# Rebalancing the first-MLP weight split between engines and the accumulating DMA, and reordering the opening of the second mixer

A Trainium2 kernel in Tile, reviewed for correctness before it was run.

## The reference

~~~python
import math
import jax, jax.numpy as jnp
from jax import lax
import numpy as np
D_MODEL = 1024
BATCH = 1
SEQ = 256
DEPTH = 2
N_MIXERS = 2
DIFF_HEADS = 8
DIFF_HEAD_DIM = D_MODEL // DIFF_HEADS // 2
MOBA_HEADS = 16
MOBA_HEAD_DIM = D_MODEL // MOBA_HEADS
MOBA_BLOCK = 256
MOBA_TOPK = 3
D_FF = 4 * D_MODEL
Q_BLOCK = 128
MOBA_Q_CHUNK = 32
RMS_EPS = 1e-6
NEG_INF = -1e30
N_DIFF_LAYERS = (DEPTH + N_MIXERS - 1) // N_MIXERS
kernel_name = "diffattn_moba_interleaved_hybrid"
def alibi_slopes(n_heads):
    return np.array([2.0 ** (-8.0 * (h + 1) / n_heads) for h in range(n_heads)], dtype=np.float32)
def lambda_init_fn(layer_idx):
    return 0.8 - 0.6 * math.exp(-0.3 * layer_idx)
def rmsnorm(x, g):
    xf = x.astype(jnp.float32)
    y = xf * lax.rsqrt(jnp.mean(xf * xf, axis=-1, keepdims=True) + RMS_EPS) * g.astype(jnp.float32)
    return y.astype(x.dtype)
def squared_relu_mlp(h, w1, w2):
    return jnp.square(jax.nn.relu(h @ w1)) @ w2
def diff_attention(h, w_in, w_out, lam_params, subln_w, lam_init):
    B, T, _ = h.shape
    H, d = DIFF_HEADS, DIFF_HEAD_DIM
    q, k, v = jnp.split(h @ w_in, 3, axis=-1)
    q = q.reshape(B, T, H, 2, d).transpose(3, 0, 2, 1, 4)
    kf = k.reshape(B, T, H, 2, d).transpose(3, 0, 2, 1, 4).astype(jnp.float32)
    v = v.reshape(B, T, H, 2 * d).transpose(0, 2, 1, 3)
    lf = lam_params.astype(jnp.float32)
    lam = jnp.exp(jnp.sum(lf[0] * lf[1])) - jnp.exp(jnp.sum(lf[2] * lf[3])) + lam_init
    slopes = jnp.asarray(alibi_slopes(H))
    kpos = jnp.arange(T)
    scale = d ** -0.5
    def block(i):
        t0 = i * Q_BLOCK
        qb = lax.dynamic_slice_in_dim(q, t0, Q_BLOCK, axis=3).astype(jnp.float32)
        s = jnp.einsum('mbhqd,mbhkd->mbhqk', qb, kf) * scale
        dist = (t0 + jnp.arange(Q_BLOCK))[:, None] - kpos[None, :]
        bias = -slopes[:, None, None] * dist.astype(jnp.float32)
        s = jnp.where(dist >= 0, s + bias, NEG_INF)
        p = jax.nn.softmax(s, axis=-1)
        a = p[0] - lam * p[1]
        return jnp.einsum('bhqk,bhke->bhqe', a.astype(v.dtype), v)
    o = lax.map(block, jnp.arange(T // Q_BLOCK))
    o = o.transpose(1, 0, 3, 2, 4).reshape(B, T, H, 2 * d)
    o = rmsnorm(o, subln_w) * (1.0 - lam_init)
    return o.reshape(B, T, H * 2 * d) @ w_out
def moba_attention(h, w_in, w_out):
    B, T, _ = h.shape
    H, dh, BLK, QC = MOBA_HEADS, MOBA_HEAD_DIM, MOBA_BLOCK, MOBA_Q_CHUNK
    q, k, v = jnp.split(h @ w_in, 3, axis=-1)
    q = q.reshape(B, T, H, dh).transpose(0, 2, 1, 3)
    k = k.reshape(B, T, H, dh).transpose(0, 2, 1, 3)
    v = v.reshape(B, T, H, dh).transpose(0, 2, 1, 3)
    NB = -(-T // BLK)
    pad = NB * BLK - T
    kp = jnp.pad(k, ((0, 0), (0, 0), (0, pad), (0, 0)))
    vp = jnp.pad(v, ((0, 0), (0, 0), (0, pad), (0, 0)))
    kb = kp.reshape(B, H, NB, BLK, dh)
    vb = vp.reshape(B, H, NB, BLK, dh)
    kmean = jnp.mean(kb.astype(jnp.float32), axis=3)
    K_SEL = min(MOBA_TOPK, NB)
    slopes = jnp.asarray(alibi_slopes(H))
    scale = dh ** -0.5
    bi = jnp.arange(B)[:, None, None, None]
    hi = jnp.arange(H)[None, :, None, None]
    def chunk(c):
        t0 = c * QC
        j = t0 // BLK
        qc = lax.dynamic_slice_in_dim(q, t0, QC, axis=2).astype(jnp.float32)
        qpos = t0 + jnp.arange(QC)
        gate = jnp.einsum('bhqd,bhnd->bhqn', qc, kmean)
        gate = jnp.where(jnp.arange(NB) < j, gate, NEG_INF)
        _, idx = lax.top_k(gate, K_SEL)
        valid = jnp.arange(K_SEL) < j
        s0 = j * BLK
        k_own = lax.dynamic_slice_in_dim(kp, s0, BLK, axis=2).astype(jnp.float32)
        v_own = lax.dynamic_slice_in_dim(vp, s0, BLK, axis=2)
        d_own = (qpos[:, None] - (s0 + jnp.arange(BLK))[None, :]).astype(jnp.float32)
        sc_own = jnp.einsum('bhqd,bhkd->bhqk', qc, k_own) * scale - slopes[:, None, None] * d_own
        sc_own = jnp.where(d_own >= 0, sc_own, NEG_INF)
        k_sel = kb[bi, hi, idx]
        v_sel = vb[bi, hi, idx]
        sel_pos = idx[..., None] * BLK + jnp.arange(BLK)
        d_sel = (qpos[None, None, :, None, None] - sel_pos).astype(jnp.float32)
        sc_sel = (jnp.einsum('bhqd,bhqkld->bhqkl', qc, k_sel.astype(jnp.float32)) * scale
                  - slopes[None, :, None, None, None] * d_sel)
        sc_sel = jnp.where(valid[:, None], sc_sel, NEG_INF)
        sc = jnp.concatenate([sc_own, sc_sel.reshape(B, H, QC, K_SEL * BLK)], axis=-1)
        p = jax.nn.softmax(sc, axis=-1)
        p_own = p[..., :BLK].astype(v.dtype)
        p_sel = p[..., BLK:].reshape(B, H, QC, K_SEL, BLK).astype(v.dtype)
        return (jnp.einsum('bhqk,bhkd->bhqd', p_own, v_own)
                + jnp.einsum('bhqkl,bhqkld->bhqd', p_sel, v_sel))
    o = lax.map(chunk, jnp.arange(T // QC))
    o = o.transpose(1, 0, 3, 2, 4).reshape(B, T, H * dh)
    return o @ w_out
def setup_inputs(seed: int = 0) -> dict:
    key = jax.random.key(seed)
    ks = jax.random.split(key, 10)
    f32 = jnp.float32
    x = jax.random.normal(ks[0], (BATCH, SEQ, D_MODEL), f32)
    attn_norm = 1.0 + 0.02 * jax.random.normal(ks[1], (DEPTH, D_MODEL), f32)
    w_in = jax.random.normal(ks[2], (DEPTH, D_MODEL, 3 * D_MODEL), f32) * D_MODEL ** -0.5
    w_out = jax.random.normal(ks[3], (DEPTH, D_MODEL, D_MODEL), f32) * D_MODEL ** -0.5
    diff_lambda = 0.1 * jax.random.normal(ks[4], (N_DIFF_LAYERS, 4, DIFF_HEAD_DIM), f32)
    diff_subln = 1.0 + 0.02 * jax.random.normal(ks[5], (N_DIFF_LAYERS, 2 * DIFF_HEAD_DIM), f32)
    mlp_norm = 1.0 + 0.02 * jax.random.normal(ks[6], (DEPTH, D_MODEL), f32)
    w_ff1 = jax.random.normal(ks[7], (DEPTH, D_MODEL, D_FF), f32) * D_MODEL ** -0.5
    w_ff2 = jax.random.normal(ks[8], (DEPTH, D_FF, D_MODEL), f32) * D_FF ** -0.5
    final_norm = 1.0 + 0.02 * jax.random.normal(ks[9], (D_MODEL,), f32)
    return {"x": x, "attn_norm": attn_norm, "w_in": w_in, "w_out": w_out,
            "diff_lambda": diff_lambda, "diff_subln": diff_subln, "mlp_norm": mlp_norm,
            "w_ff1": w_ff1, "w_ff2": w_ff2, "final_norm": final_norm}
def reference(x, attn_norm, w_in, w_out, diff_lambda, diff_subln, mlp_norm, w_ff1, w_ff2, final_norm):
    h = x
    for i in range(DEPTH):
        hn = rmsnorm(h, attn_norm[i])
        if i % N_MIXERS == 0:
            li = i // N_MIXERS
            m = diff_attention(hn, w_in[i], w_out[i], diff_lambda[li], diff_subln[li], lambda_init_fn(i))
        else:
            m = moba_attention(hn, w_in[i], w_out[i])
        h = h + m
        h = h + squared_relu_mlp(rmsnorm(h, mlp_norm[i]), w_ff1[i], w_ff2[i])
    return rmsnorm(h, final_norm)
_drawn_inputs = setup_inputs
def setup_inputs(seed=0):
    import zlib
    import numpy as np
    out = dict(_drawn_inputs(seed))
    spreads = {}
    factors = {'diff_lambda': 5.625, 'diff_subln': 3.4, 'final_norm': 8.005, 'mlp_norm': 4.487}
    for name, (base, spread) in spreads.items():
        noise = np.random.default_rng([zlib.crc32(name.encode()), seed]).standard_normal(out[name].shape)
        drawn = base * np.exp(spread * noise) if base else spread * noise
        out[name] = __import__('jax').numpy.asarray(drawn.astype(out[name].dtype))
    for name, factor in factors.items():
        out[name] = (out[name] * factor).astype(out[name].dtype)
    return out
~~~

## The kernel before

This version passed the check below.

~~~python
import math
from contextlib import ExitStack
import concourse.bass as bass
import concourse.tile as tile
from concourse import mybir
from concourse.masks import make_identity
from concourse._compat import with_exitstack
F32 = mybir.dt.float32
F32R = mybir.dt.float32r
AF = mybir.ActivationFunctionType
ALU = mybir.AluOpType
P = 128
D = 1024
T = 256
NT = T // P
KC = D // P
FF = 4096
NPAIR = 8
HD = 64
EPS = 1e-6
BIG = 1e33
RING = 2048
LOOK = 3
PIECE = 1024
WARM = 12
LATER = 150
SOONER = 100
OWN = 3
@with_exitstack
def kernel_body(
    ctx: ExitStack,
    tc: tile.TileContext,
    x: bass.AP,
    attn_norm: bass.AP,
    w_in: bass.AP,
    w_out: bass.AP,
    diff_lambda: bass.AP,
    diff_subln: bass.AP,
    mlp_norm: bass.AP,
    w_ff1: bass.AP,
    w_ff2: bass.AP,
    final_norm: bass.AP,
    out: bass.AP,
):
    nc = tc.nc
    lam_init = 0.8 - 0.6 * math.exp(0.0)
    const = ctx.enter_context(tc.tile_pool(name="const", bufs=1))
    wraw = ctx.enter_context(tc.tile_pool(name="wraw", bufs=4))
    wsp = ctx.enter_context(tc.tile_pool(name="wsp", bufs=5))
    work = ctx.enter_context(tc.tile_pool(name="work", bufs=2))
    phase = {}
    def enter(name):
        leave()
        phase["ctx"] = tc.tile_pool(name=name, bufs=2)
        phase["pool"] = phase["ctx"].__enter__()
    def leave():
        if "ctx" in phase:
            phase.pop("ctx").__exit__(None, None, None)
    def ptile(*a, **k):
        return phase["pool"].tile(*a, **k)
    psum = ctx.enter_context(tc.tile_pool(name="psum", bufs=2, space=bass.MemoryType.PSUM))
    xs = const.tile([P, NT, D], F32, name="xs")
    x_v = x[0].rearrange("(t p) d -> p t d", p=P)
    grow0 = const.tile([KC, P], F32, name="grow0")
    NV = 3 * KC + 1
    grow = const.tile([NV, P], F32, name="grow")
    enter("mix0")
    lamt = ptile([1, 4, HD], F32, tag="on", name="lamt", bufs=3)
    def load_small():
        for k, src in enumerate((mlp_norm[0], attn_norm[1], mlp_norm[1])):
            nc.gpsimd.dma_start(grow[k * KC:(k + 1) * KC], src.rearrange("(a b) -> a b", b=P))
        nc.gpsimd.dma_start(grow[3 * KC:], diff_subln)
        nc.gpsimd.dma_start(lamt, diff_lambda[0][None])
    units = []
    def unit(shape, pieces):
        units.append(dict(shape=shape, pieces=pieces))
        return len(units) - 1
    U = {}
    for i in range(2):
        qkv = w_in[i].rearrange("(kc d) c -> d kc c", d=P)
        wo = w_out[i].rearrange("(h e) d -> e h d", e=P)
        f1 = w_ff1[i].rearrange("(kc d) f -> d kc f", d=P)
        f2 = w_ff2[i].rearrange("(f p) d -> p f d", p=P)
        def qk_unit(h):
            U[i, "qk", h] = unit([P, 2, KC, P], [
                ((slice(None), s, slice(a, a + n)), qkv[:, a:a + n, s * D + h * P: s * D + (h + 1) * P])
                for s in range(2) for n in ((KC, 4)[i == 0 and h == 0],) for a in range(0, KC, n)])
        def v_unit(g):
            for a in range(2):
                U[i, "v", g, a] = unit([P, 4, 512], [
                    ((slice(None),), qkv[:, 4 * a:4 * a + 4, 2 * D + g * 512: 2 * D + (g + 1) * 512])])
        qk_unit(0)
        v_unit(0)
        for h in range(1, 5):
            qk_unit(h)
        v_unit(1)
        for h in range(5, 8):
            qk_unit(h)
        for n in range(2):
            for a in range(2):
                U[i, "wo", n, a] = unit([P, 4, 512], [
                    ((slice(None),), wo[:, 4 * a:4 * a + 4, n * 512:(n + 1) * 512])])
        def f1_unit(j, a):
            c = j * 512 + a * 256
            U[i, "f1", j, a] = unit([P, KC, 256], [((slice(None),), f1[:, :, c:c + 256])])
            if j:
                units[-1]["how"] = "partly"
        def f2_unit(j, a):
            U[i, "f2", j, a] = unit([P, 2, D], [
                ((slice(None),), f2[:, 4 * j + 2 * a: 4 * j + 2 * a + 2, :])])
            units[-1]["how"] = "sums" if (j, a) != (7, 1) else RING
        for a in range(2):
            f1_unit(0, a)
        for j in range(1, 8):
            for a in range(2):
                f1_unit(j, a)
                f2_unit(j - 1, a)
        for a in range(2):
            f2_unit(7, a)
    def letters(shape):
        return "p a b c -> p (a b c)" if len(shape) == 4 else "p a b -> p (a b)"
    def load(u):
        d = units[u]
        raw = wraw.tile(d["shape"], F32, tag="raw", name=f"raw{u}")
        for where, src in d["pieces"]:
            nc.sync.dma_start(raw[where], src)
        d["raw"] = raw
    def split_tiles(u):
        d = units[u]
        if "hi" not in d:
            d["hi"] = wsp.tile(d["shape"], F32R, tag="hi", name=f"hi{u}")
            d["lo"] = wsp.tile(d["shape"], F32R, tag="lo", name=f"lo{u}")
        return d["raw"], d["hi"], d["lo"]
    def split_piece(u, c, n, eng=nc.vector):
        split_part(*(k.rearrange(letters(units[u]["shape"]))[:, c:c + n] for k in split_tiles(u)), eng)
    def split_sums(u):
        raw, hi, lo = split_tiles(u)
        d = units[u]
        h = D // 2
        d["thi"] = thi = ptile([P, 3, h], F32R, tag="thi", name=f"thi{u}")
        d["tlo"] = tlo = ptile([P, 3, h], F32R, tag="tlo", name=f"tlo{u}")
        ts = ptile([P, 2, h], F32, tag="ts", name=f"ts{u}")
        tt, sub = nc.vector.tensor_tensor, ALU.subtract
        r4 = raw.rearrange("p f (n c) -> p (f n) c", n=2)
        tt(ts, r4[:, 1:2].to_broadcast([P, 2, h]), r4[:, 0:4:3], op=sub)
        split_part(r4[:, 2], thi[:, 0], tlo[:, 0])
        tt(r4[:, 1], r4[:, 3], ts[:, 0], op=sub)
        tt(r4[:, 2], r4[:, 2], r4[:, 1], op=sub)
        split_part(*(k.rearrange("p a b -> p (a b)") for k in (ts, thi[:, 1:], tlo[:, 1:])))
        split_part(*(k.rearrange("p a b -> p (a b)") for k in (raw, hi, lo)))
    def split_partly(u):
        raw, hi, lo = split_tiles(u)
        k = slice(OWN, KC)
        nc.scalar.activation(hi[:, k], raw[:, k], AF.Copy)
        nc.scalar.activation(lo[:, k], hi[:, k].bitcast(F32), AF.Copy, scale=-1.0)
        nc.gpsimd.dma_start(lo[:, k], units[u]["pieces"][0][1][:, k], accum_op=ALU.add)
        split_part(raw[:, :OWN], hi[:, :OWN], lo[:, :OWN])
    def split_part(r, h, l, eng=nc.vector):
        nc.scalar.activation(h, r, AF.Copy)
        eng.tensor_tensor(l, r, h.bitcast(F32), op=ALU.subtract)
    state = dict(loaded=0, done=0, ahead=0)
    def load_until(u):
        while state["loaded"] < min(len(units), u):
            load(state["loaded"])
            state["loaded"] += 1
    def split_until(u):
        with tc.high_priority(offset=-LATER):
            while state["done"] < min(len(units), u):
                u0 = state["done"]
                how = units[u0].get("how")
                if how == "sums":
                    split_sums(u0)
                elif how == "partly":
                    split_partly(u0)
                else:
                    piece = how or PIECE
                    for c in range(0, RING, piece):
                        split_piece(u0, c, piece)
                state["done"] += 1
    def need(*key):
        u = U[key]
        load_until(u + 7)
        split_until(u + 1 + state["ahead"])
        return units[u]["hi"], units[u]["lo"]
    ident = const.tile([P, P], F32, name="ident")
    make_identity(nc, ident)
    half = const.tile([P, 2], F32, name="half")
    nc.gpsimd.memset(half, -0.5)
    disti = ptile([P, 384], F32, tag="bias", name="disti", bufs=4)
    dist = const.tile([P, 384], F32, name="dist")
    nc.gpsimd.iota(disti[:, :P], pattern=[[-1, P]], base=0, channel_multiplier=1,
                   allow_small_or_imprecise_dtypes=True)
    nc.gpsimd.iota(disti[:, P:], pattern=[[-1, T]], base=P, channel_multiplier=1,
                   allow_small_or_imprecise_dtypes=True)
    nc.gpsimd.affine_select(out=dist[:, :P], in_=disti[:, :P], pattern=[[-1, P]], base=0,
                            channel_multiplier=1, compare_op=ALU.is_ge, fill=BIG)
    nc.gpsimd.affine_select(out=dist[:, P:], in_=disti[:, P:], pattern=[[-1, T]], base=P,
                            channel_multiplier=1, compare_op=ALU.is_ge, fill=BIG)
    BANKS = dict(mm=(0, 1), tp=(2, 3), acc=(4, 5, 6, 7))
    turn = dict(mm=0, tp=0, acc=0)
    def bank(n, name):
        return psum.tile([P, 512], F32, tag=f"b{n}", name=name, bufs=1)
    def ps(tag, name, bufs=2):
        n = BANKS[tag][turn[tag] % len(BANKS[tag])]
        turn[tag] += 1
        return bank(n, name)
    mm = nc.tensor.matmul
    gT = const.tile([P, KC + NV], F32, name="gT")
    GS = KC + 3 * KC
    def load_gains():
        t = ps("tp", "gps")
        nc.tensor.transpose(t[:, :NV], grow, ident[:NV, :NV])
        nc.vector.tensor_copy(gT[:, KC:], t[:, :NV])
        nc.vector.tensor_scalar(gT[:, GS:], gT[:, GS:], 1.0 - lam_init, None, op0=ALU.mult)
    nlam = const.tile([P, 1], F32, name="nlam")
    lam_ab = ptile([1, 4, HD], F32, tag="on", name="lampr", bufs=3)
    lam_s = const.tile([1, 4], F32, name="lamsm")
    def lambda_sums():
        nc.vector.memset(lam_ab[:, 2:4], 1.0)
        nc.vector.tensor_tensor(lam_ab[:, 0:2], lamt[:, 0::2], lamt[:, 1::2], op=ALU.mult)
        nc.vector.reduce_sum(lam_s[:, 0:2], lam_ab[:, 0:2], axis=mybir.AxisListType.X)
    def lambda_out():
        nc.scalar.activation(lam_s[:, 2:4], lam_s[:, 0:2], AF.Exp)
        nc.vector.tensor_tensor(lam_s[:, 0:1], lam_s[:, 3:4], lam_s[:, 2:3], op=ALU.subtract)
        nc.vector.tensor_scalar(lam_s[:, 0:1], lam_s[:, 0:1], lam_init, None, op0=ALU.subtract)
        t = ps("tp", "lamps")
        mm(t[:, :1], lam_ab[:, 2:4].rearrange("p a b -> p (a b)"), lam_s[:, 0:1], start=True, stop=True)
        nc.vector.tensor_copy(nlam, t[:, :1])
    xT = {}
    def x_out(xt, kc, src, gcol):
        g = gT[:, gcol: gcol + 1]
        nc.scalar.activation(xt[:, kc, :T], src, AF.Copy, scale=g)
        nc.vector.scalar_tensor_tensor(xt[:, kc, T:], src, g, xt[:, kc, :T].bitcast(F32),
                                       op0=ALU.mult, op1=ALU.subtract)
    def boundary(key, n, gcol):
        if n == 0:
            xT[key] = work.tile([P, KC, 2 * T], F32R, tag="xT", name=f"xT_{key}", bufs=1)
        xt = xT[key]
        t_ps = [ps("tp", f"xtp_{key}_{n}_{j}") for j in range(2)]
        for j in range(2):
            for t in range(NT):
                for c in range(2):
                    kc = n * 4 + c * 2 + j
                    nc.tensor.transpose(t_ps[j][:, c * T + t * P: c * T + (t + 1) * P],
                                        xs[:, t, kc * P:(kc + 1) * P], ident)
        for c in range(2):
            for j in range(2):
                kc = n * 4 + c * 2 + j
                x_out(xt, kc, t_ps[j][:, c * T:(c + 1) * T], gcol + kc)
    def sumsq(key, t, n, parts):
        junk = work.tile([P, 512], F32, tag="junk", name=f"junk_{key}_{t}_{n}", bufs=1)
        nc.scalar.activation(junk, xs[:, t, n * 512:(n + 1) * 512], AF.Square,
                             accum_out=parts[:, t, n:n + 1])
    def new_parts(key):
        return work.tile([P, NT, 2], F32, tag="parts", name=f"parts_{key}")
    def mean_eps(key, parts):
        v = work.tile([P, NT], F32, tag="mv", name=f"mv_{key}")
        nc.vector.tensor_tensor(v, parts[:, :, 0], parts[:, :, 1], op=ALU.add)
        nc.vector.tensor_scalar(v, v, 1.0 / D, EPS, op0=ALU.mult, op1=ALU.add)
        return v
    def rsqrt(key, v):
        r = work.tile([P, NT], F32, tag="rs", name=f"rs_{key}")
        nc.gpsimd.tensor_tensor(r, v, half, op=ALU.pow)
        return r
    def start():
        nc.sync.dma_start(xs[:, 0], x_v[:, 0])
        nc.scalar.dma_start(grow0, attn_norm[0].rearrange("(a b) -> a b", b=P))
        nc.sync.dma_start(xs[:, 1], x_v[:, 1])
        load_until(4)
        load_small()
        load_until(6)
        warm = const.tile([P, 2], F32, name="warm")
        nc.vector.memset(warm, 0.0)
        nc.scalar.activation(warm[:, 1:], warm[:, :1], AF.Exp)
        t_ps = ps("mm", "wps")
        for k in range(WARM):
            nc.tensor.transpose(t_ps[:, :P], ident, ident)
        nc.tensor.transpose(t_ps[:, P:P + KC], grow0, ident[:KC, :KC])
        nc.vector.tensor_copy(gT[:, :KC], t_ps[:, P:P + KC])
        parts = new_parts("x")
        xt = xT[0, "a"] = work.tile([P, KC, 2 * T], F32R, tag="xT", name="xT_0a", bufs=1)
        x_ps = [ps(tag, f"xtp0_{j}", bufs) for j, (tag, bufs) in
                enumerate([("acc", 4)] * 4 + [("tp", 2)] * 2 + [("mm", 2)])]
        x_ps = [t_ps[:, :T] for t_ps in x_ps] + [x_ps[4][:, T:]]
        for t in range(NT):
            for kc in range(KC):
                nc.tensor.transpose(x_ps[kc][:, t * P:(t + 1) * P], xs[:, t, kc * P:(kc + 1) * P], ident)
        for n in range(2):
            sumsq("x", 0, n, parts)
        for kc in range(KC):
            x_out(xt, kc, x_ps[kc], kc)
            if kc in (0, 3):
                split_piece(0, kc // 3 * 512, 512)
            if kc == 6:
                split_piece(0, 1024, 512, nc.gpsimd)
        split_piece(0, 1536, 512, nc.gpsimd)
        for c in range(0, RING, 512):
            split_piece(1, c, 512)
        state["done"] = 2
        for n in range(2):
            sumsq("x", 1, n, parts)
        return parts
    slopes8 = [2.0 ** (-8.0 * (h + 1) / 8) for h in range(8)]
    slopes16 = [2.0 ** (-8.0 * (h + 1) / 16) for h in range(16)]
    def mixer(i, parts):
        R = ptile([P, 2 * T], F32, tag="R", name=f"R{i}", bufs=1)
        S = {}
        def root_r():
            S["r"] = rsqrt(f"a{i}", mean_eps(f"a{i}", parts))
        def scale_r():
            r = S["r"]
            t_ps = ps("tp", f"rps{i}")
            for t in range(NT):
                nc.tensor.transpose(t_ps[:, t * P:(t + 1) * P], r[:, t:t + 1].to_broadcast([P, P]), ident)
            nc.scalar.activation(R[:, :T], t_ps[:, :T], AF.Copy, scale=-HD ** -0.5)
            nc.scalar.activation(R[:, T:], t_ps[:, :T], AF.Copy)
        def qk(h, s, k0, k1, out=True):
            hi, lo = need(i, "qk", h)
            if s == 0 and k0 == 0:
                S["z", h] = ps("mm", f"z{i}_{h}")
            z = S["z", h][:, s * T:(s + 1) * T]
            for kc in range(k0, k1):
                xh, xl = xt[:, kc, :T], xt[:, kc, T:]
                mm(z, hi[:, s, kc], xh, start=s == 0 and kc == 0, stop=False, skip_group_check=True)
                mm(z, hi[:, s, kc], xl, start=False, stop=False, skip_group_check=True)
                mm(z, lo[:, s, kc], xh, start=False, stop=s == 1 and kc == KC - 1, skip_group_check=True)
            if s == 1 and k1 == KC and out:
                qk_out(h)
        def qk_out(h):
            o = ptile([P, 2 * T], F32, tag="qk", name=f"qk{i}_{h}", bufs=4)
            with tc.high_priority(offset=SOONER):
                nc.vector.tensor_tensor(o, S["z", h], R, op=ALU.mult)
            S["qk", h] = o[:, :T], o[:, T:]
        def v(g, a):
            hi, lo = need(i, "v", g, a)
            if a == 0:
                S["vp", g] = [ps("acc", f"v{i}_{g}_{t}", 4) for t in range(NT)]
            for t in range(NT):
                o = S["vp", g][t]
                for c in range(4):
                    kc = 4 * a + c
                    xh, xl = (xt[:, kc, b + t * P: b + (t + 1) * P] for b in (0, T))
                    mm(o, xh, hi[:, c], start=kc == 0, stop=False)
                    mm(o, xh, lo[:, c], start=False, stop=False)
                    mm(o, xl, hi[:, c], start=False, stop=kc == KC - 1)
                if a == 1:
                    vs = ptile([P, 512], F32, tag="vs", name=f"vs{i}_{g}_{t}", bufs=4)
                    nc.scalar.activation(vs, o, AF.Copy, scale=S["r"][:, t:t + 1])
                    S["v", g, t] = vs
        blocks = ((0, slice(0, P)), (1, slice(P, 384)))
        def scores(*hs):
            for h in hs:
                S["sp", h] = [ps("acc", f"s{i}_{h}_{m}", 4) for m in range(2)]
            for h in hs:
                q, k = S["qk", h]
                for t, cols in blocks:
                    for m in range(2):
                        hp = slice(m * HD, (m + 1) * HD)
                        mm(S["sp", h][m][:, cols], q[hp, t * P:(t + 1) * P], k[hp, :(t + 1) * P],
                           start=True, stop=True)
            for h in hs:
                soft(h, h >= 6)
        def soft(h, last):
            sl = [slopes8[h]] * 2 if i == 0 else slopes16[2 * h: 2 * h + 2]
            bias = []
            for m in range(2 if i else 1):
                b = ptile([P, 384], F32, tag="bias", name=f"bias{i}_{h}_{m}", bufs=4)
                nc.gpsimd.tensor_scalar(b, dist, sl[m], 1.0, op0=ALU.mult, op1=ALU.mult)
                bias.append(b)
            mn = ptile([P, 2, 2], F32, tag="mn", name=f"mn{i}_{h}")
            sums = ptile([P, 2, 2], F32, tag="sums", name=f"sums{i}_{h}", bufs=3)
            sp = S["sp", h]
            e = [ptile([P, 384], F32, tag="e", name=f"e{i}_{h}_{m}", bufs=5) for m in range(2)]
            for t, cols in blocks:
                for m in range(2):
                    s = ptile([P, T], F32, tag="s", name=f"sb{i}_{h}_{m}_{t}", bufs=4)
                    s = s[:, :(t + 1) * P]
                    nc.vector.tensor_tensor_reduce(
                        s, sp[m][:, cols], bias[m if i else 0][:, cols], scale=1.0, scalar=3e38,
                        op0=ALU.add, op1=ALU.min, accum_out=mn[:, m, t:t + 1])
                    nc.scalar.activation(e[m][:, cols], s, AF.Exp, bias=mn[:, m, t:t + 1], scale=-1.0,
                                         accum_out=sums[:, m, t:t + 1])
            c = ptile([P, 2, 2], F32, tag="c", name=f"c{i}_{h}", bufs=4)
            if i == 0:
                nc.vector.reciprocal(c[:, 0], sums[:, 1])
                nc.vector.scalar_tensor_tensor(c[:, 0], sums[:, 0], nlam, c[:, 0], op0=ALU.mult, op1=ALU.mult)
                nc.vector.scalar_tensor_tensor(c[:, 1], sums[:, 0], EPS, sums[:, 0], op0=ALU.mult, op1=ALU.mult)
                for t, cols in blocks:
                    nc.vector.scalar_tensor_tensor(e[0][:, cols], e[1][:, cols], c[:, 0, t:t + 1],
                                                   e[0][:, cols], op0=ALU.mult, op1=ALU.add)
                S["a", h], S["c", h] = [e[0]], c[:, 1]
            else:
                nc.vector.reciprocal(c, sums)
                for t, cols in blocks:
                    for m in range(2):
                        eng = nc.vector if last else nc.gpsimd
                        eng.tensor_scalar(e[m][:, cols], e[m][:, cols], c[:, m, t:t + 1], None, op0=ALU.mult)
                S["a", h] = e
        def a2(h):
            S["aT", h] = []
            for m, a in enumerate(S["a", h]):
                t_ps = ps("tp", f"at{i}_{h}_{m}")
                for b in range(3):
                    nc.tensor.transpose(t_ps[:, b * P:(b + 1) * P], a[:, b * P:(b + 1) * P], ident)
                aT = ptile([P, 3, P], F32, tag="aT", name=f"aT{i}_{h}_{m}", bufs=4)
                nc.scalar.activation(aT.rearrange("p a b -> p (a b)"), t_ps[:, :384], AF.Copy)
                S["aT", h].append(aT)
        def o_out(h, src, g):
            oT = ptile([P, 2 * T], F32R, tag="act", name=f"oT{i}_{h}", bufs=8)
            if g is None:
                nc.scalar.activation(oT[:, :T], src, AF.Copy)
                nc.vector.tensor_tensor(oT[:, T:], src, oT[:, :T].bitcast(F32), op=ALU.subtract)
            else:
                nc.scalar.activation(oT[:, :T], src, AF.Copy, scale=g)
                nc.vector.scalar_tensor_tensor(oT[:, T:], src, g, oT[:, :T].bitcast(F32),
                                               op0=ALU.mult, op1=ALU.subtract)
            S["oT", h] = oT
        def a3(*hs):
            O = {h: ps("tp", f"o{i}_{h}") for h in hs}
            if i == 1:
                for h in hs:
                    for kt in range(NT):
                        for m, aT in enumerate(S["aT", h]):
                            vc = slice((h % 4) * P + m * HD, (h % 4) * P + (m + 1) * HD)
                            mm(O[h][m * HD:(m + 1) * HD, kt * P:T], S["v", h // 4, kt][:, vc],
                               aT[:, 2 * kt: 2 + kt].rearrange("p a b -> p (a b)"),
                               start=kt == 0, stop=kt == 1, skip_group_check=True)
                for h in hs:
                    o_out(h, O[h][:, :T], None)
                return
            for h in hs:
                o = O[h]
                aT, = S["aT", h]
                vc = slice((h % 4) * P, (h % 4 + 1) * P)
                for t in range(NT):
                    for kt in range(t + 1):
                        mm(o[:, t * P:(t + 1) * P], aT[:, t + kt], S["v", h // 4, kt][:, vc],
                           start=kt == 0, stop=kt == t)
                on = ptile([P, NT, P], F32, tag="on", name=f"on{i}_{h}", bufs=3)
                sq = ptile([P, NT], F32, tag="sq", name=f"sq{i}_{h}")
                junk = work.tile([P, 512], F32, tag="junk", name=f"sj{i}_{h}", bufs=1)
                for t in range(NT):
                    nc.scalar.activation(junk[:, :P], o[:, t * P:(t + 1) * P], AF.Square,
                                         accum_out=sq[:, t:t + 1])
                v2 = ptile([P, NT], F32, tag="v2", name=f"v2{i}_{h}")
                nc.vector.scalar_tensor_tensor(v2, sq, 1.0 / P, S["c", h], op0=ALU.mult, op1=ALU.add)
                ro = rsqrt(f"o{i}_{h}", v2)
                for t in range(NT):
                    nc.vector.tensor_scalar(on[:, t], o[:, t * P:(t + 1) * P], ro[:, t:t + 1], None, op0=ALU.mult)
                S["on", h] = on
        def a4(h):
            if i == 1:
                return
            t_ps = ps("tp", f"ot{i}_{h}")
            for t in range(NT):
                nc.tensor.transpose(t_ps[:, t * P:(t + 1) * P], S["on", h][:, t], ident)
            with tc.high_priority(offset=SOONER if h in (4, 5) else 0):
                o_out(h, t_ps[:, :T], gT[:, GS:])
        def wo(n, t, *hs):
            if ("wo", n, t) not in S:
                S["wo", n, t] = ps("acc", f"wo{i}_{n}_{t}", 4) if n else ps("mm", f"wo{i}_{n}_{t}")
                S["wocount", n, t] = 0
            o = S["wo", n, t]
            for h in hs:
                hi, lo = need(i, "wo", n, h // 4)
                k = S["wocount", n, t]
                S["wocount", n, t] += 1
                oh, ol = (S["oT", h][:, b + t * P: b + (t + 1) * P] for b in (0, T))
                mm(o, oh, hi[:, h % 4], start=k == 0, stop=False)
                mm(o, oh, lo[:, h % 4], start=False, stop=False)
                mm(o, ol, hi[:, h % 4], start=False, stop=k == NPAIR - 1)
        parts2 = new_parts(f"m{i}")
        def wo_out(n, t):
            xc = xs[:, t, n * 512:(n + 1) * 512]
            nc.vector.tensor_tensor(xc, S["wo", n, t], xc, op=ALU.add)
        if i == 0:
            with tc.manual_schedule():
                parts = start()
                root_r()
                xt = xT[i, "a"]
                qk(0, 0, 0, 8, out=False)
                qk(0, 1, 0, 8, out=False)
                v(0, 0)
                split_until(3)
                lambda_sums()
                scale_r()
                qk_out(0)
                split_until(5)
                v(0, 1)
                lambda_out()
                load_gains()
            state["ahead"] = LOOK
        else:
            xt = xT[i, "a"]
            qk(0, 0, 0, 4); qk(0, 1, 0, 4)
            v(0, 0)
            root_r()
            scale_r()
            qk(0, 0, 4, 8); qk(0, 1, 4, 8)
            v(0, 1)
        with tc.manual_schedule(engines={mybir.EngineType.PE}):
            qk(1, 0, 0, 8); qk(1, 1, 0, 8)
            for p in range(1, 4):
                A, B = 2 * p, 2 * p + 1
                a, b = A - 4, B - 4
                qk(A, 0, 0, 8)
                if i == 1 and p > 1:
                    a2(b)
                scores(A - 2, B - 2)
                if i == 0 and p > 1:
                    a3(b)
                qk(A, 1, 0, 8)
                if p > 1:
                    if i == 0:
                        a4(a)
                    else:
                        a3(a, b)
                qk(B, 0, 0, 8)
                if i == 0:
                    a2(A - 2)
                    if p > 1:
                        a4(b)
                qk(B, 1, 0, 8)
                if p == 2:
                    v(1, 0); v(1, 1)
                if i == 0:
                    a3(A - 2)
                    a2(B - 2)
                else:
                    a2(A - 2)
            def wo0(*hs):
                for h in hs:
                    wo(0, 0, h); wo(0, 1, h)
            if i == 0:
                wo0(0)
                a3(5)
                scores(6, 7)
                wo0(1)
                a4(4)
                wo0(2)
                a4(5)
                wo0(3, 4)
                a2(6)
                wo0(5)
                a3(6)
                a2(7)
                wo(1, 0, 0, 1)
                a3(7)
                wo(1, 0, 2, 3)
                a4(6)
                wo(1, 0, 4, 5)
                a4(7)
            else:
                wo0(0)
                a2(5)
                scores(6, 7)
                wo0(1)
                a3(4, 5)
                wo0(2, 3)
                a2(6)
                wo(1, 0, 0, 1)
                a2(7)
                wo0(4, 5)
                a3(6, 7)
                wo(1, 0, 2, 3, 4, 5)
            wo0(6)
            wo(1, 0, 6)
            wo(1, 1, 0, 1, 2)
            wo(0, 0, 7)
            wo_out(0, 0)
            wo(0, 1, 7)
            wo_out(0, 1)
            for t in range(NT):
                sumsq(f"m{i}", t, 0, parts2)
            wo(1, 0, 7)
            wo_out(1, 0)
            wo(1, 1, 3)
            boundary((i, "m"), 0, (1 + 2 * i) * KC)
            wo(1, 1, 4, 5, 6, 7)
            wo_out(1, 1)
            for t in range(NT):
                sumsq(f"m{i}", t, 1, parts2)
        return parts2
    SEVEN = {1: (0, ("hi", "lo"), (0, 0), 2), 6: (6, ("hi", "lo"), (0, 1), 3), 7: (5, ("thi", "tlo"), 2, 1),
             4: (3, ("hi", "lo"), (1, 0), 4), 2: (2, ("thi", "tlo"), 0, 5), 5: (4, ("thi", "tlo"), 1, 6),
             3: (7, ("hi", "lo"), (1, 1), 7)}
    H = D // 2
    def mlp(i, parts):
        enter(f"mlp{i}")
        xt = xT[i, "m"]
        v = mean_eps(f"m{i}", parts)
        r2 = work.tile([P, NT], F32, tag="r2", name=f"r2_{i}")
        nc.vector.reciprocal(r2, v)
        NP = FF // P // 2
        Z = {}
        G = {}
        def f1(f, k0, k1):
            p = f // 2
            hi, lo = need(i, "f1", p // 2, p % 2)
            c = slice((f % 2) * P, (f % 2 + 1) * P)
            if k0 == 0 and f % 2 == 0:
                Z[p] = bank(int(p == 1), f"f{i}_{p}")
            z = Z[p][:, (f % 2) * T:(f % 2 + 1) * T]
            for kc in range(k0, k1):
                xh, xl = xt[:, kc, :T], xt[:, kc, T:]
                mm(z, hi[:, kc, c], xh, start=f % 2 == 0 and kc == 0, stop=False, skip_group_check=True)
                mm(z, hi[:, kc, c], xl, start=False, stop=False, skip_group_check=True)
                mm(z, lo[:, kc, c], xh, start=False, stop=f % 2 == 1 and kc == KC - 1, skip_group_check=True)
            if f % 2 and k1 == KC:
                hidden(p)
        def hidden(p):
            gh, gl = (ptile([P, 8, P], F32R, tag=k, name=f"{k}{i}_{p}", bufs=3) for k in ("gh", "gl"))
            g = ptile([P, 8, P], F32, tag="g", name=f"g{i}_{p}")
            a = g[:, :4].rearrange("p a b -> p (a b)")
            nc.scalar.activation(a, Z[p], AF.Relu)
            nc.scalar.activation(a, a, AF.Square)
            n = 4
            if p < NP - 1:
                tt = nc.vector.tensor_tensor
                tt(g[:, 4], g[:, 1], g[:, 3], op=ALU.add)
                tt(g[:, 5:7], g[:, 1:5:3], g[:, 0:1].to_broadcast([P, 2, P]), op=ALU.subtract)
                tt(g[:, 7], g[:, 2], g[:, 6], op=ALU.subtract)
                n = 8
            split_part(*(k[:, :n].rearrange("p a b -> p (a b)") for k in (g, gh, gl)))
            G[p] = gh, gl
        M = {}
        LAST = NP - 1
        def f2(p, ks):
            need(i, "f2", p // 2, p % 2)
            u = units[U[i, "f2", p // 2, p % 2]]
            gh, gl = G[p]
            for k in ks:
                g, names, w, n = SEVEN[k]
                if type(w) is tuple:
                    hi, lo = (u[q][:, w[0], w[1] * H:w[1] * H + H] for q in names)
                else:
                    hi, lo = (u[q][:, w] for q in names)
                if p == 0:
                    M[k] = bank(n, f"m{i}_{k}")
                for x, y in ((gh, hi), (gh, lo), (gl, hi)):
                    mm(M[k], x[:, g], y, start=p == 0 and x is gh and y is hi,
                       stop=p == LAST - 1 and x is gl, skip_group_check=True)
        def direct(t, a, b, o, opens=False):
            hi, lo = need(i, "f2", LAST // 2, LAST % 2)
            gh, gl = G[LAST]
            for f in range(2):
                for x, y in ((gh, hi), (gh, lo), (gl, hi)):
                    mm(o, x[:, 2 * f + t], y[:, f, a:b], start=opens and f == 0 and x is gh and y is hi,
                       stop=f == 1 and x is gl, skip_group_check=True)
        def add(t, n, src):
            xc = xs[:, t, n * H:(n + 1) * H]
            nc.vector.scalar_tensor_tensor(xc, src, r2[:, t:t + 1], xc, op0=ALU.mult, op1=ALU.add)
        um = []
        def m_out(k):
            tt = nc.vector.tensor_tensor
            if k == 1:
                for q in range(2):
                    t = ptile([P, 2, H], F32, tag="ts", name=f"um{i}_{q}")
                    um.extend((t[:, 0], t[:, 1]))
                nc.scalar.activation(um[0], M[1], AF.Copy)
                add(0, 0, um[0])
            elif k == 6:
                tt(um[1], M[6], um[0], op=ALU.add)
            elif k == 7:
                tt(um[2], M[7], um[1], op=ALU.add)
            elif k == 5:
                tt(um[3], M[5], um[2], op=ALU.add)
                add(1, 1, um[3])
                tt(um[1], M[5], um[1], op=ALU.add)
            elif k == 4:
                tt(um[0], M[4], um[2], op=ALU.add)
                add(1, 0, um[0])
            elif k == 3:
                tt(um[1], M[3], um[1], op=ALU.add)
                add(0, 1, um[1])
            else:
                add(0, 0, M[2])
        def product(k):
            for p in range(LAST - 2, LAST):
                f2(p, (k,))
        f1(0, 0, 4)
        boundary((i, "m"), 1, (1 + 2 * i) * KC)
        for f in range(1, 4):
            f1(f, 0, 4)
        for f in range(4):
            f1(f, 4, 8)
        for p in range(2, NP):
            f1(2 * p, 0, 8)
            f1(2 * p + 1, 0, 8)
            if p < LAST:
                f2(p - 2, SEVEN)
        if i == 0:
            parts3 = new_parts("e0")
            for k in (1, 6, 7):
                product(k)
                m_out(k)
            for k, t in ((4, 1), (2, 0)):
                product(k)
                direct(t, 0, H, M[k])
                m_out(k)
            for t in range(NT):
                sumsq(f"e{i}", t, 0, parts3)
            product(5)
            m_out(5)
            product(3)
            direct(0, H, D, M[3])
            m_out(3)
            rest = bank(0, "rest")
            direct(1, H, D, rest, opens=True)
            boundary((1, "a"), 0, 2 * KC)
            add(1, 1, rest)
            for t in range(NT):
                sumsq(f"e{i}", t, 1, parts3)
            boundary((1, "a"), 1, 2 * KC)
            turn.update(mm=0, tp=0, acc=2)
        else:
            fg = wraw.tile([P, D], F32, tag="raw", name="fg")
            nc.sync.dma_start(fg, final_norm[None].to_broadcast([P, D]))
            junk = work.tile([P, 512], F32, tag="junk", name="junkf", bufs=1)
            vt = [work.tile([P, 6], F32, tag="vt", name=f"vt{t}") for t in range(NT)]
            xg = wraw.tile([P, NT, D], F32, tag="raw", name="xg")
            def out_piece(t, a, b, queue):
                queue.dma_start(out[0, t * P:(t + 1) * P, a:b], xg[:, t, a:b])
            def y_add(t, a, b, src):
                xc = xs[:, t, a:b]
                nc.vector.scalar_tensor_tensor(xc, src, r2[:, t:t + 1], xc, op0=ALU.mult, op1=ALU.add)
            def y_sq(t, a, b, k, eng="act"):
                xc = xs[:, t, a:b]
                if eng == "dve":
                    nc.vector.tensor_tensor_reduce(junk[:, :b - a], xc, xc, scale=1.0 / D, scalar=0.0,
                                                   op0=ALU.mult, op1=ALU.add, accum_out=vt[t][:, k:k + 1])
                else:
                    nc.scalar.activation(junk[:, :b - a], xc, AF.Square, scale=D ** -0.5, accum_out=vt[t][:, k:k + 1])
            def gain(t, a, b):
                nc.gpsimd.tensor_tensor(xg[:, t, a:b], xs[:, t, a:b], fg[:, a:b], op=ALU.mult)
            def fold(t, k):
                v = vt[t]
                if k == 0:
                    nc.vector.tensor_scalar(v[:, 3:4], v[:, 0:1], EPS, None, op0=ALU.add)
                else:
                    nc.vector.tensor_tensor(v[:, 3:4], v[:, 3:4], v[:, k:k + 1], op=ALU.add)
            def root(t):
                nc.gpsimd.tensor_tensor(vt[t][:, 5:6], vt[t][:, 3:4], half[:, 0:1], op=ALU.pow)
                return vt[t][:, 5:6]
            def scale_act(t, a, b, r):
                nc.scalar.activation(xg[:, t, a:b], xg[:, t, a:b], AF.Copy, scale=r)
            for k in (1, 6, 7, 5):
                product(k)
                m_out(k)
            rest = bank(0, "rest")
            direct(1, H, D, rest, opens=True)
            add(1, 1, rest)
            product(4)
            direct(1, 0, H, M[4])
            m_out(4)
            with tc.manual_schedule():
                product(3)
                direct(0, H, D, M[3])
                y_sq(1, 512, 1024, 0)
                gain(1, 512, 1024)
                y_sq(1, 0, 512, 1)
                gain(1, 0, 512)
                fold(1, 0)
                fold(1, 1)
                r1 = root(1)
                m_out(3)
                product(2)
                direct(0, 0, T, M[2][:, :T])
                scale_act(1, 512, 1024, r1)
                out_piece(1, 512, 1024, nc.sync)
                y_sq(0, 512, 1024, 0)
                gain(0, 512, 1024)
                add(0, 0, M[2])
                fold(0, 0)
                y_sq(0, 0, 256, 1)
                scale_act(1, 0, 512, r1)
                out_piece(1, 0, 512, nc.sync)
                tail = bank(1, "tail")[:, :T]
                direct(0, T, H, tail, opens=True)
                y_add(0, 256, 512, tail)
                y_sq(0, 256, 512, 2, "dve")
                fold(0, 1)
                fold(0, 2)
                r0 = root(0)
                nc.vector.scalar_tensor_tensor(xg[:, 0, 0:256], xs[:, 0, 0:256], r0, fg[:, 0:256], op0=ALU.mult, op1=ALU.mult)
                out_piece(0, 0, 256, nc.sync)
                scale_act(0, 512, 1024, r0)
                out_piece(0, 512, 1024, nc.scalar)
                nc.vector.scalar_tensor_tensor(xg[:, 0, 256:512], xs[:, 0, 256:512], r0, fg[:, 256:512], op0=ALU.mult, op1=ALU.mult)
                out_piece(0, 256, 512, nc.sync)
        return parts3 if i == 0 else None
    parts = None
    for i in range(2):
        if i:
            enter(f"mix{i}")
        parts = mixer(i, parts)
        parts = mlp(i, parts)
    leave()
_INS = ["x", "attn_norm", "w_in", "w_out", "diff_lambda", "diff_subln", "mlp_norm", "w_ff1", "w_ff2",
        "final_norm"]
_OUTS = [((1, 256, 1024), "float32")]
def kernel(**inputs):
    import numpy as _np
    import concourse.bacc as _bacc
    import concourse.tile as _tile
    from concourse import mybir as _mybir
    from concourse.bass_utils import run_bass_kernel_spmd as _run
    nc = _bacc.Bacc("TRN2", target_bir_lowering=False, num_devices=1)
    arrays, args = {}, []
    for name in _INS:
        a = _np.ascontiguousarray(inputs[name])
        arrays[f"in_{name}_dram"] = a
        args.append(nc.dram_tensor(f"in_{name}_dram", a.shape, _mybir.dt.from_np(a.dtype), kind="ExternalInput").ap())
    for i, (shape, dtype) in enumerate(_OUTS):
        dt = _mybir.dt.from_np(_np.dtype(dtype))
        args.append(nc.dram_tensor(f"out_{i}_dram", shape, dt, kind="ExternalOutput").ap())
    with _tile.TileContext(nc) as tc:
        kernel_body(tc, *args)
    r = _run(nc, [arrays], core_ids=[0])
    got = tuple(r.results[0][f"out_{i}_dram"] for i in range(len(_OUTS)))
    return got[0]
~~~

## The change

The change moves work between engines without touching the arithmetic. More of each "partly" split first-MLP weight unit is finished by ScalarE and VectorE (five of eight chunks instead of three), and the units of group j = 1 are split wholly on those engines in one 2048-column piece. In the second mixer, the second half of head pair 0's q/k projection is issued before the transposes that build the row-scale tile `R`. TensorE then has matmuls to run while the inverse root mean square is still being computed.

~~~diff
--- before.py
+++ after.py
@@ -24,9 +24,9 @@
 PIECE = 1024
 WARM = 12
 LATER = 150
 SOONER = 100
-OWN = 3
+OWN = 5
 @with_exitstack
 def kernel_body(
     ctx: ExitStack,
     tc: tile.TileContext,
@@ -103,9 +103,9 @@
         def f1_unit(j, a):
             c = j * 512 + a * 256
             U[i, "f1", j, a] = unit([P, KC, 256], [((slice(None),), f1[:, :, c:c + 256])])
             if j:
-                units[-1]["how"] = "partly"
+                units[-1]["how"] = "partly" if j > 1 else RING
         def f2_unit(j, a):
             U[i, "f2", j, a] = unit([P, 2, D], [
                 ((slice(None),), f2[:, 4 * j + 2 * a: 4 * j + 2 * a + 2, :])])
             units[-1]["how"] = "sums" if (j, a) != (7, 1) else RING
@@ -494,10 +494,10 @@
             xt = xT[i, "a"]
             qk(0, 0, 0, 4); qk(0, 1, 0, 4)
             v(0, 0)
             root_r()
+            qk(0, 0, 4, 8); qk(0, 1, 4, 8)
             scale_r()
-            qk(0, 0, 4, 8); qk(0, 1, 4, 8)
             v(0, 1)
         with tc.manual_schedule(engines={mybir.EngineType.PE}):
             qk(1, 0, 0, 8); qk(1, 1, 0, 8)
             for p in range(1, 4):
~~~

## The check

The check is the build for the chip, then a run in the instruction-level simulator with its race detector on. The run must end, and the outputs must be finite and agree with the reference within bounds. The ways it can end:

A. it passes
B. a data race: two accesses to the same memory (SBUF, PSUM or DRAM) that nothing orders, a PSUM bank conflict among them
C. a semaphore race: a wait that different increments can meet, or an increment or clear that is not ordered with a wait and can change what the wait sees
D. deadlock or hang: instructions wait on each other for ever, whether the build finds the cycle, the simulator stops, or the run times out
E. NaN or inf turns up in an output or on the way
F. wrong values: finite, but they differ from the reference by more than the check allows
G. a read of memory that was never written or still holds another tile's data, or an access out of bounds
H. the build refuses the kernel: no space, an operand or instruction that the hardware rules do not allow, or a check of the builder such as low-precision accumulation
I. the chip stops the program with an error

## The review, before the run

**The reordered opening of mixer 1 (highest risk).** `R = ptile([P, 2 * T], F32, tag="R", name=f"R{i}", bufs=1)` is a fresh tile for each mixer. Its only writers are the two activations in `scale_r()`, into `R[:, :T]` and `R[:, T:]`. Its only reader is `qk_out`, through `nc.vector.tensor_tensor(o, S["z", h], R, op=ALU.mult)`.

`qk` ends with `if s == 1 and k1 == KC and out: qk_out(h)`, and `out` defaults to True. Tracing the new order for i = 1:

- `qk(0, 0, 0, 4); qk(0, 1, 0, 4)`: k1 = 4, so there is no evacuation.
- `v(0, 0)`: a = 0, so nothing is evacuated.
- `root_r()`: writes `S["r"]` only.
- `qk(0, 0, 4, 8)`: s = 0, so there is no evacuation.
- `qk(0, 1, 4, 8)`: s = 1, k1 = 8 = KC and out is True, so `qk_out(0)` is emitted here and reads all 512 columns of `R1`.
- `scale_r()`: the first write of `R1` comes only now.

Tile derives dependencies from the order of the code. The read has no earlier write to wait on, and the later activations become writes after that read. `tc.high_priority(offset=SOONER)` changes priority only and cannot create the missing edge.

Mixer 0 uses the same order safely because it passes `out=False` on both calls and invokes `qk_out(0)` after `scale_r()`. The moved line in mixer 1 lacks that protection. In the old code `scale_r()` preceded these calls.

`R1` belongs to the new pool `mix1`, so `R0`'s contents do not serve it. A tile gets its slot at its first write, so at this read `R1` has none. The bytes it could occupy were last used by `mlp0` tiles. The likely report is a read of an unwritten tile or of bytes owned by an earlier one. If the read were let through, `qk1_0` would carry wrong q and k for MoBA heads 0 and 1, giving NaN or wrong values. Pairs 1 to 7 read `R1` after `scale_r()` and are sound.

**The `OWN` change.** `k = slice(5, 8)` covers three chunks through activation, negated copy and `accum_op=ALU.add`. `split_part(raw[:, :OWN], ...)` covers the other five. The two ranges are disjoint and together cover all eight. The DMA source slice `[:, k]` matches `lo[:, k]`. The accumulating DMA follows the write of `-hi` to the same tile, an ordering Tile tracks. Safe.

**Group j = 1 as RING.** `how` is 2048, so it matches neither string and `piece = how or PIECE` gives a single trip. `[P, 8, 256]` flattens to 2048 columns. `hi` and `lo` are fully written before `f1` reads them. Safe.

**Weight slots.** The sequence of distinct units reaching `need` is unchanged: qk 0, v(0,0), qk 0 again, v(0,1). Load depth, `raw` bufs 4 and `hi`/`lo` bufs 5 see the same order. Safe.

**PSUM.** `z1_0` holds an mm bank, v(0,·) two acc banks and `rps1` a tp bank. The reorder adds no `ps()` call between these, so the turns do not change. The q/k group keeps one `start`, at s = 0 and kc = 0, and the columns of s = 1 rely on cleared bits as before. Safe.

**v evacuation.** `v(0, 1)` reads `S["r"]`, set by `root_r()` earlier. Safe.

**Numerics.** Both splitting routes compute raw − hi. No tolerance concern.

**Semaphores.** All are generated by Tile, and the change adds no manual wait.

**Least trusted place:** `qk(0, 0, 4, 8); qk(0, 1, 4, 8)` standing above `scale_r()` in the i = 1 branch. A repair passes `out=False` there and calls `qk_out(0)` after `scale_r()`.

Chances: A 3%, B 3%, C 1%, D 6%, E 7%, F 5%, G 68%, H 6%, I 1%.

Forecast: G.

## The result

The version read memory that it had not written, or went out of bounds.

~~~text
RuntimeError: Attempt to read data for sbuf tensor R1_3249 (id: 441) accessed memory that's potentially conflicting with
  - thi46_2995 (line 60, id: 415)
~~~

## The repair

A later version passed the same check. Against the failing version:

~~~diff
--- before.py
+++ after.py
@@ -495,8 +495,9 @@
             qk(0, 0, 0, 4); qk(0, 1, 0, 4)
             v(0, 0)
             root_r()
-            qk(0, 0, 4, 8); qk(0, 1, 4, 8)
+            qk(0, 0, 4, 8); qk(0, 1, 4, 8, out=False)
             scale_r()
+            qk_out(0)
             v(0, 1)
         with tc.manual_schedule(engines={mybir.EngineType.PE}):
             qk(1, 0, 0, 8); qk(1, 1, 0, 8)
~~~

## Why

**The fault.** It is a read emitted ahead of the writes it needs. In the i = 1 branch of `mixer`, the change moved `qk(0, 0, 4, 8); qk(0, 1, 4, 8)` above `scale_r()`. These lines look like pure TensorE work, but `qk` ends with `if s == 1 and k1 == KC and out: qk_out(h)`, and `out` defaults to True.

The call `qk(0, 1, 4, 8)` has s = 1 and k1 = 8 = KC, so it also emits `qk_out(0)`. That function reads all of `R` in `nc.vector.tensor_tensor(o, S["z", h], R, op=ALU.mult)`. The only writers of `R` are the two activations in `scale_r()`, which now come later in the code.

The order in mixer 1 is therefore:

1. `R1` is declared at the top of `mixer`, with no write.
2. `qk(0, 1, 4, 8)` emits the read of `R1`.
3. `scale_r()` emits the first writes of `R1`.

Dependencies follow code order, so the read has no earlier write to wait for. The later activations can only be ordered after it.

**The message.** `R1` comes from the pool opened by `enter("mix1")`, which first closes the `mlp0` pool, so its bytes may reuse `mlp0` space. The other tile, `thi46`, is named by `split_sums` for unit 46.

Counting the units of layer 0 from zero:

- The q/k and v units take 0 to 11.
- The `wo` units take 12 to 15.
- `f1` of group 0 takes 16 and 17.
- Groups j = 1 to 7 take four each, 18 to 45.
- Unit 46 is `U[0, "f2", 7, 0]`, which uses "sums" and allocates its `thi` from `mlp0`.

Since nothing had written `R1`, those bytes still counted as `thi46` when the read ran, and the simulator refused it.

**The repair.** `qk(0, 1, 4, 8, out=False)` suppresses the hidden read, and `qk_out(0)` after `scale_r()` puts it behind both writes. Both lines are needed: the first removes the early read, and the second keeps `S["qk", 0]` being produced for `scores`. This is the pattern the mixer 0 branch already uses.

It is a cure. `qk1_0` is now computed from the real scale, and the read has a true dependency on the writes. The reordering of the matmuls stays, so moving the matmuls was harmless; only the evacuation that travelled with them was wrong.

`OWN = 5` and `"partly" if j > 1 else RING` have nothing to do with the fault. The repair leaves both in place and the later version passes.

**Not settled.** The message does not name the reading instruction, though the code leaves only `qk_out(0)`. It does not show how much of `R1` overlaps `thi46`, or what values the read would have returned.

## On a chip

Yes, by the code: `qk_out(0)` would multiply the projection by whatever SBUF held, by the message probably at least in part leftover `thi46` data, so q and k of MoBA heads 0 and 1 would be wrong. The Trainium skill's page "SBUF — State Buffer" reports engine accesses outside a tensor simply touching whatever is allocated there, which suggests no ownership guard on the chip; no chip run of this kernel is shown.

## The review in hindsight

The forecast was right in letter and cause. The deciding step was tracing each moved call through the tail of `qk` with numbers: "s = 1, k1 = 8 = KC and out is True, so `qk_out(0)` is emitted here and reads all 512 columns of `R1`." Comparing with mixer 0, which passes `out=False`, confirmed the mismatch and gave the repair that was later made.

It also placed the stale bytes correctly, in tiles of `mlp0`; counting the units shows that the name `thi46`, known only from the message, fits that pool. One phrase is loose: "at this read `R1` has none", said of the slot. The message shows that `R1` did have an address overlapping `thi46` when the read ran; what was missing was any write before the read. This does not affect the conclusion.

Its clearance of `OWN`, the RING split, the weight slots and the PSUM turns is borne out, since the passing version keeps both splitting changes and the new order of the matmuls.

## What to carry to other kernels

When a call is moved, list everything the helper emits for those exact arguments, including work behind a default flag or a last-iteration condition. For each tile the helper reads, check that writes covering all it reads stand earlier in the code: Tile orders a read after writes already emitted, and neither priority nor intent supplies a missing one. If a sibling branch uses the same order with an extra flag, as mixer 0 does with `out=False`, find out what the flag protects before copying the order.
